# A change to a kernel

A Trainium2 kernel in raw Bass. Each change is traced through the code before it is run; then its result is given, and at the end why.

## The inputs

From the reference program:

~~~python
D_MODEL = 2048
BATCH = 1
SEQ = 256
DEPTH = 1
ALPHA = (2.0 * DEPTH) ** 0.25
BETA = (8.0 * DEPTH) ** -0.25
LN_EPS = 1e-5
RMS_EPS = 1e-5
SSD_D_INNER = 2 * D_MODEL
SSD_HEAD_DIM = 64
SSD_N_HEADS = SSD_D_INNER // SSD_HEAD_DIM
SSD_N_GROUPS = 8
SSD_HEADS_PER_GROUP = SSD_N_HEADS // SSD_N_GROUPS
SSD_D_STATE = 128
SSD_CONV_W = 4
SSD_CONV_DIM = SSD_D_INNER + 2 * SSD_N_GROUPS * SSD_D_STATE
SSD_CHUNK = 128
GLA_N_HEADS = 4
GLA_D_KEY = D_MODEL // 2
GLA_D_VALUE = D_MODEL
GLA_HEAD_K = GLA_D_KEY // GLA_N_HEADS
GLA_HEAD_V = GLA_D_VALUE // GLA_N_HEADS
GLA_GATE_RANK = 16
GLA_GATE_NORMALIZER = 16.0
GLA_CHUNK = 64
D_FF = 4 * D_MODEL
IN_SPLIT_SIZES = (SSD_D_INNER, SSD_CONV_DIM, SSD_N_HEADS, GLA_D_KEY, GLA_D_KEY, GLA_D_VALUE, GLA_D_VALUE, GLA_GATE_RANK, D_MODEL, D_MODEL)
D_IN_PROJ = SSD_D_INNER + SSD_CONV_DIM + SSD_N_HEADS + 2 * GLA_D_KEY + 2 * GLA_D_VALUE + GLA_GATE_RANK + 2 * D_MODEL
_first_inputs = first_inputs
DEPTH_2 = 2
GRID_W = 64
def setup_inputs(seed=0):
    out = dict(first_inputs(seed))
    for name, value in second_inputs(seed + 1).items():
        if name != "x":
            out[name + "_2"] = value
    return out
def setup_inputs(seed=0):
    import zlib
    import numpy as np
    out = dict(_drawn_inputs(seed))
    spreads = {}
    factors = {'norm_pre_2': 4.485,
     'norm_post_2': 6.879,
     'a_q_norm_2': 8.0,
     'a_k_norm_2': 8.0,
     'b_q_norm_2': 8.0,
     'b_kv_norm_2': 8.0,
     'c_rpb_2': 8.0}
    for name, (base, spread) in spreads.items():
        noise = np.random.default_rng([zlib.crc32(name.encode()), seed]).standard_normal(out[name].shape)
        drawn = base * np.exp(spread * noise) if base else spread * noise
        out[name] = __import__('jax').numpy.asarray(drawn.astype(out[name].dtype))
    for name, factor in factors.items():
        out[name] = (out[name] * factor).astype(out[name].dtype)
    return out
~~~

## The kernel

This version passes the check below. Parts that the changes do not touch are left out, as marked.

~~~python
from contextlib import ExitStack
import numpy as np
import concourse.bass as bass
import concourse.mybir as mybir
F32 = mybir.dt.float32
F32R = mybir.dt.float32r
ALU = mybir.AluOpType
ACT = mybir.ActivationFunctionType
AX = mybir.AxisListType.X
P = 128
S = 256
NT = S // P
# ... lines 13 to 26 left out
SSD_G, SSD_HG, SSD_P, SSD_N = 8, 8, 64, 128
SSD_H = SSD_G * SSD_HG
CONV_W = 4
CONV_T = 6
WARM, WARM_ON = 8, 9
GLA_H, GLA_K, GLA_V, GLA_C, GLA_R = 4, 256, 512, 64, 16
FF = 4 * D
ALPHA = 2.0 ** 0.25
COL_Z = 0
COL_XBC = SSD_IN
COL_BC = COL_XBC + SSD_IN
COL_DT = COL_XBC + SSD_IN + 2 * SSD_G * SSD_N
COL_Q = COL_DT + SSD_H
COL_K = COL_Q + GLA_H * GLA_K
COL_V = COL_K + GLA_H * GLA_K
COL_G = COL_V + D
COL_GK = COL_G + D
COL_GATE = COL_GK + GLA_R
N_IN = COL_GATE + 2 * D
LAYERS = 2
HD = 128
A_H, A_KV, B_H, C_H = 8, 2, 4, 4
B_QL, B_KVL, B_ROPE = 512, 256, 64
GRID = 64
ROWS = S // GRID
WIN_R, WIN_C = 8, 16
UNIT_H = 4
UW = UNIT_H * HD
QW = HD + B_ROPE
C2_AQ = 0
C2_AK = C2_AQ + A_H * HD
C2_AV = C2_AK + A_KV * HD
C2_AG = C2_AV + A_KV * HD
C2_CQ = C2_AG + A_H * HD
C2_CKV = C2_CQ + B_QL
C2_KR = C2_CKV + B_KVL
C2_BG = C2_KR + B_ROPE
C2_Q = C2_BG + B_H * HD
C2_K = C2_Q + C_H * HD
C2_V = C2_K + C_H * HD
C2_G = C2_V + C_H * HD
N_IN2 = C2_G + C_H * HD
DR = 2 * ROWS - 1
DC = 2 * WIN_C - 1
MASKED = -1.0e30
CH = SSD_HG * SSD_P
HB = SSD_HG // 2
DEC_PARTS = tuple((t, hb) for t in range(NT) for hb in range(2))
CONV_BANK = (4, 5, 6)
SSD_UPPER = 4
CHUNKS = ((0, 0), (1, 0), (0, 1), (1, 1), (2, 0), (3, 0), (2, 1), (3, 1))
HALVED = 4
RESIDUAL = (((-2, 0, True), (-1, 1, True), (0, 2, True), (1, 0, False), (2, 3, True), (3, 1, False), (4, 2, False),
             (6, 3, False)),
            ((-2, 0, True), (-2, 1, True), (-1, 2, True), (-1, 3, True), (0, 0, False), (1, 1, False), (2, 2, False),
# ... lines 82 to 88 stand in the diff
GLA_STEP = {"gk": 0, "qk": 3, "cs": 8, "att": 13, "o": 17, "out": 20}
class Tally:
    def __init__(self, nc, ctx, name, values, step=1):
        self.sem = ctx.enter_context(nc.semaphore(name))
        self.name, self.step, self.n = name, step, 0
        self.table = values.get(name)
        self.values = {}
    def __call__(self, *key):
        self.n += self.step
        self.values[key] = self.n
        return self.sem, self.step
    def __getitem__(self, key):
        key = key if isinstance(key, tuple) else (key,)
        return self.sem, 1 if self.table is None else self.table[key]
    @property
    def now(self):
        return self.sem, self.n
class Stage:
    def __init__(self, nc, ctx, name, values, engines="pe act dve"):
        made = {e: Tally(nc, ctx, f"{name}_{e}", values) for e in engines.split()}
        self.pe, self.act, self.dve, self.pool = (made.get(e) for e in ("pe", "act", "dve", "pool"))
        self.all = list(made.values())
class Block:
    def __init__(self, number, first, weight, x0, kts, n, kind, info, every):
        self.number, self.first, self.weight, self.x0, self.kts, self.n = number, first, weight, x0, kts, n
        self.kind, self.info, self.every = kind, info, every
        self.half = number % 2
        self.pieces = max(1, kts // QK)
        self.per = min(QK, kts)
        self.last = first + self.pieces - 1
        self.order, self.tiles = list(range(self.pieces)), None
        self.before, self.ends, self.flush = [], False, False
        self.halved, self.own, self.turns = {}, None, {}
    def tile(self, q, k):
        n = self.order[q] * QK + k
        return self.tiles[n] if self.tiles else self.x0 + n
    @property
    def drain_at(self):
        return min(DRAIN, self.pieces - 1)
    @property
    def store_at(self):
        return min(STORE, self.pieces - 1)
def in_turn(blocks):
    order, group = [], []
    def close():
        order.extend((b, q, (t,)) for t in range(NT) for b, q in group)
        group.clear()
    last = None
    for b in blocks:
# ... lines 138 to 175 left out
def tokens(t):
    return slice(t * P, (t + 1) * P)
# ... lines 178 to 183 left out
def schedule(i):
# ... lines 185 to 211 left out
    into(COL_BC).before = [("start",)]
    block(lambda q: w_dt(q) + w_gk(q), 0, KT, SSD_H + GLA_R, "shared_in")
    beside(into(COL_BC + BLK), "shared", at=0)
    for j in range(2, 2 * SSD_G * SSD_N // BLK):
        into(COL_BC + j * BLK)
    for g in range(SSD_G):
# ... lines 218 to 224 left out
    for g in range(SSD_G):
        sides.append((SSD_FIRST + g * SSD_PACE, "ssd", (g,)))
    at = SSD_FIRST + SSD_G * SSD_PACE
# ... lines 228 to 304 left out
def emit(nc, ctx, values, i, out):
# ... lines 306 to 324 left out
    ident = sb("ident", [P, P])
    columns = sb("columns", [P, LAYERS, KT])
    bank = [ctx.enter_context(nc.psum_tensor(f"bank{b}", [P, BLK], F32)) for b in range(8)]
# ... lines 328 to 362 left out
    load = [tally(f"load{n}", 16) for n in range(4)]
# ... lines 364 to 372 left out
    other_in = tally("other_in", 16)
    side_out = tally("side_out", 16)
    out_done = tally("out_done", 16)
    result_out = tally("result_out", 16)
    start = stage("start")
    shared = stage("shared", "pe act dve pool")
    ssd = stage("ssd")
    turned = stage("turned")
    gla = stage("gla")
    merge = stage("merge")
    total_up = stage("total", "act dve")
    edge = stage("edge")
    tail = tally("tail")
    hidden = stage("hidden", "pe act dve")
    unit = stage("unit")
    post = stage("post", "act dve")
    def both_landed(b):
        return [sent_off(c) for n in range(2) for c in [last_store(b, n)] if c is not None]
    def sent_off(c):
        return (branch_out if c.kind == "ssd_branch" else stored)[c.half][c.number]
    def last_store(b, half):
        done = [c for c in blocks[:b.number + 1] if c.half == half and c.kind in ("dram", "shared_in", "ssd_branch")]
        return done[-1] if done else None
    def store_before(b):
        return last_store(blocks[b.number - 1], b.half) if b.number else None
    def drained_by(b):
        if b.kind == "shared_in":
            return drain_act[b.number]
        return drain_dve[b.number] if b.own is None else edge.dve["sum", b.own, b.info[1], NT - 1]
    start_of = {}
    for b in blocks:
        start_of.setdefault((b.kind, *b.info), b)
    room = Room()
    xin = room(NT, D)
    room = Room()
    TAB = 10
    DT, AA, CS, EC, DW, DD = 0, 2, 4, 6, 8, 9
    tab = room(TAB, SSD_H)
    tri, ones = room(P), room(P)
    t_a, t_b, t_c = room(NT, SSD_H), room(NT, SSD_H), room(NT, SSD_H)
    alog, dt_bias = room(SSD_H), room(SSD_H)
    gt = room(TAB, SSD_HG)
    uin = room(NT, CONV_T * P)
    z = room(NT, CH)
    cw = room(CONV_T, CONV_W + 1)
    nw = room(CH)
    ut = room(CONV_T, S + CONV_W - 1)
    cv = room(CONV_T, S)
    xt = room(NT, CH)
# ... lines 422 to 431 stand in the diff
    tri64 = room(P)
    most, least = room(GLA_C), room(GLA_C)
    gnw = room(GLA_V)
    gkw = room(GLA_H, GLA_K)
    g_q, g_k, g_v, g_g = room(NT, GLA_K), room(NT, GLA_K), room(NT, GLA_V), room(NT, GLA_V)
    gk = room(NT, GLA_K)
    dk, last = room(2, 2 * NT), room(2, 2 * NT)
    osum = room(2, 1)
    att = room(NT + 1, P)
    assert room.at <= 3 * D
    room = Room(3 * D)
    s_gate, s_grow = room(NT, BLK), room(BLK)
    e1, e2, e3 = room(NT, GLA_K), room(NT, GLA_K), room(NT, GLA_K)
    g_qt, g_kt = room(2, 3 * P), room(2, S)
    g_kd, g_k2 = room(2, P), room(2, P)
    g_o = room(NT, GLA_V)
    halves = [room(NT, CH) for _ in range(2)]
    room = Room()
    total = room(NT, D)
    ln_g, ln_b = room(D), room(D)
    stats, mean_var = room(NT, 6 * NB), room(NT, 2)
    work_at = room.at
    merged = room(2, NT, BLK)
    other = room(NT, BLK)
    m_gate, m_grow = room(NT, BLK), room(BLK)
    room = Room(work_at)
    hid = room(2, NT, BLK)
    ht_early = room(HT_RING, BLK)
    junk = drained[:, :, :, :].rearrange("p a t n -> p (a t n)")
    room = Room(NT * D)
    small = room(6, 8)
    kr = room(NT, B_ROPE)
    work2 = room.at
    room = Room(NT * D)
    xr, post_g, sq2, root = room(NT, D), room(D), room(NT, NB), room(2, 1)
    hts = [ht_early, room(HT_RING, BLK)]
    hs = Room(arena.shape[1] - 2)(NT, 1)
    spare = arena[:, arena.shape[1] - 3:arena.shape[1] - 2]
    tok_of = lambda c: slice(c * GLA_C, (c + 1) * GLA_C)
    part_of = lambda c: slice((c % 2) * GLA_C, (c % 2 + 1) * GLA_C)
    heads_of = lambda a: a.rearrange("p t (h n) -> p (t h) n", n=HD)
    four = lambda a: a.rearrange("p a n -> p (a n)")[:, 0:UNIT_H * S].rearrange("p (h n) -> p h n", h=UNIT_H)
    class Grouped:
        def __init__(self):
            room = Room(work2)
            self.q, self.k, self.v, self.gate = room(NT, UW), room(NT, HD), room(NT, HD), room(NT, UW)
            self.qt, self.kt, self.pt = room(UNIT_H, S), room(1, S), room(UNIT_H, S)
            self.tmp, self.tmp2 = room(NT, UW), room(NT, UW)
            self.gq, self.gk, self.cos, self.sin = room(HD), room(HD), room(NT, HD), room(NT, HD)
# ... lines 481 to 508 left out
    def tensor():
        pe = nc.tensor
        def turn(b, source, n=4):
            for k in range(n):
                op = pe.transpose(bank[b][:, k * P:(k + 1) * P], source[:, k * P:(k + 1) * P], ident[:, :])
            return op
        def turn_input(n):
# ... lines 516 to 518 left out
            for t in range(NT):
                k = 2 * n + t
                if k >= 4:
                    pe.wait_ge(*start.dve["lo", k - 4])
                turn(4 + k % 4, xin[:, t, n * BLK:(n + 1) * BLK]).then_inc(*start.pe("turned", k))
# ... lines 524 to 528 left out
            zeros(WARM)
            turn_input(0)
            zeros(WARM_ON)
            yield
        def shared_columns(b, q):
            p = b.first + q
            r = p % SPLIT_RING
            pe.wait_ge(*split_lo[p])
            o = bank[2 * b.half][0:b.n, 0:S]
            for k in range(b.per):
                xk = b.tile(q, k)
                a, z_ = q == 0 and k == 0, q == b.pieces - 1 and k == b.per - 1
                pe.matmul(o, w_lo[:, r, k, 0:b.n], x_hi[:, xk, :], start=a, stop=False)
                pe.matmul(o, w_hi[:, r, k, 0:b.n], x_hi[:, xk, :], start=False, stop=False)
                op = pe.matmul(o, w_hi[:, r, k, 0:b.n], x_lo[:, xk, :], start=False, stop=z_)
            op.then_inc(*summed(p))
        def ssd_shared():
            yield 5
            pe.wait_ge(*drain_act[start_of["shared_in",].number])
            for t in range(NT):
                op = pe.transpose(bank[6][:, t * SSD_H:(t + 1) * SSD_H], drained[0:SSD_H, 1, 0, tokens(t)],
                                  ident[0:SSD_H, 0:SSD_H])
            pe.wait_ge(*columns_in[LAYERS - 1])
            n = LAYERS * KT
            op = pe.transpose(bank[6][:, P:P + n], drained[0:n, 1, 1, 0:P], ident[0:n, 0:n])
            op.then_inc(*shared.pe("dt"))
            yield 13
            pe.wait_ge(*shared.dve["aa"])
            pe.wait_ge(*load[0]["shared"])
            n2 = NT * SSD_H
            pe.matmul(bank[4][:, 0:n2], tri, flat(tab[:, AA:AA + 2, :]), start=True, stop=True)
            pe.wait_ge(*shared.pool["ones"])
            pe.matmul(bank[5][:, 0:n2], ones, flat(tab[:, AA:AA + 2, :]), start=True, stop=True).then_inc(
                *shared.pe("cs"))
            yield 16
            pe.wait_ge(*shared.dve["cs"])
            pe.transpose(bank[6][:, 0:P], flat(tab[:, CS:CS + 2, :]), ident[:, :]).then_inc(*shared.pe("cst"))
        def ssd_group(g):
            yield SSD_STEP["u"]
            if g == 0:
                pe.wait_ge(*shared.act["cst"])
            elif g <= SSD_UPPER:
                pe.wait_ge(*ssd.dve["lo", g - 1, NT - 1])
            else:
                pe.wait_ge(*ssd.dve["both", g - 1])
            pe.wait_ge(*load[0]["ssd", g])
            for n in (2, 0, 1):
                for c in (2 * n, 2 * n + 1):
                    for t in range(NT):
# ... lines 578 to 589 stand in the diff
                for c in range(4):
# ... lines 591 to 599 stand in the diff
                        pe.wait_ge(*ssd.dve["dec", g, t, h // HB])
# ... lines 601 to 610 stand in the diff
                for t in range(NT):
                    turn(5 + t, xt[:, t, :]).then_inc(*ssd.pe("out", g, t))
        def turned_lower():
            for n in range(4):
                for t in range(NT):
# ... lines 616 to 622 stand in the diff
            if h == 0:
                pe.wait_ge(*load[2]["low"])
                pe.wait_ge(*ssd.dve["out", SSD_G - 1])
            else:
                pe.wait_ge(*gla.act["cross", h - 1])
                pe.wait_ge(*gla.dve["att", h - 1])
            for t in range(NT):
                op = pe.matmul(bank[4][:, t * GLA_K:(t + 1) * GLA_K], lowt[0:GLA_R + 1, tokens(t)],
                               gkw[0:GLA_R + 1, h, :], start=True, stop=True)
            op.then_inc(*gla.pe("gk", h))
            yield GLA_STEP["qk"]
            pe.wait_ge(*load[0]["gla", h])
            if h:
                pe.wait_ge(*gla.dve["normed", h - 1, NT - 1])
            for src, b, name in ((g_q, 5, "q"), (g_k, 6, "k")):
                for kk in range(2):
                    for t in range(NT):
                        op = pe.transpose(bank[b][:, kk * S + t * P:kk * S + (t + 1) * P],
                                          src[:, t, kk * P:(kk + 1) * P], ident[:, :])
                op.then_inc(*gla.pe("turned_" + name, h))
            yield GLA_STEP["cs"]
            pe.wait_ge(*gla.dve["gk", h])
            for kk in range(2):
                for t in range(NT):
                    op = pe.matmul(bank[4][:, kk * S + t * P:kk * S + (t + 1) * P], gk[:, t, kk * P:(kk + 1) * P],
                                   tri64, start=True, stop=True)
            op.then_inc(*gla.pe("cs", h))
            yield GLA_STEP["att"]
            pe.wait_ge(*gla.act["left", h, 2])
            pe.wait_ge(*gla.dve["k2", h])
            for c in range(2 * NT):
                t = c // 2
                for kk in range(2):
                    pe.matmul(bank[4][part_of(c), t * P + (c % 2) * GLA_C:t * P + (c % 2 + 1) * GLA_C],
                              g_kt[:, kk, tok_of(c)], g_qt[:, kk, tok_of(c)], start=(kk == 0), stop=(kk == 1))
            for t in range(NT):
                for kk in range(2):
                    pe.matmul(bank[4][0:GLA_C, t * P + GLA_C:(t + 1) * P], g_kd[:, kk, tok_of(t)],
                              g_qt[:, kk, tok_of(2 * t + 1)], start=(kk == 0), stop=(kk == 1))
            for kk in range(2):
                later = g_qt[:, kk, P:3 * P].rearrange("p (a b) -> p a b", a=2)[:, :, 0:GLA_C]
                op = pe.matmul(bank[4][:, 2 * P:3 * P].rearrange("p (a b) -> p a b", a=2), g_k2[:, kk, :], later,
                               start=(kk == 0), stop=(kk == 1))
            op.then_inc(*gla.pe("att", h))
            yield GLA_STEP["o"]
            pe.wait_ge(*gla.dve["att", h])
            pe.wait_ge(*gla.act["cross", h])
            for t in range(NT):
                op = pe.matmul(bank[5 + t][:, :], att[:, t, :], g_v[:, t, :], start=True, stop=(t == 0))
# ... lines 672 to 684 left out
        def turn_chunk(n, m):
            c, t = CHUNKS[m]
            if m >= 4:
                pe.wait_ge(*(edge.act["ht", n, m - 4] if n else edge.dve["lo", n, m - 4]))
            pe.wait_ge(*edge.dve["y", n, m])
            turn(4 + m % 4, total[:, t, c * BLK:(c + 1) * BLK]).then_inc(*edge.pe("turned", n, m))
# ... lines 691 to 699 left out
        def turn_heads(key, source, banks, width, heads):
            for hh in range(heads):
                for t in range(NT):
                    op = pe.transpose(bank[banks[hh // 2]][0:width, (hh % 2) * S + t * P:(hh % 2) * S + (t + 1) * P],
                                      source(hh, t), ident[:, :])
            op.then_inc(*unit.pe(*key))
        def attend(key, at, parts, value, probs, pt, gate):
            yield at
            pe.wait_ge(*unit.act["kt", *key])
            for t in range(NT):
                for hh in range(UNIT_H):
                    o_ = bank[4 + 2 * t + hh // 2][:, (hh % 2) * S:(hh % 2 + 1) * S]
                    for n, (qf, kf) in enumerate(parts):
                        op = pe.matmul(o_, qf(hh)[:, tokens(t)], kf(hh), start=(n == 0), stop=(n == len(parts) - 1))
                op.then_inc(*unit.pe("scores", *key, t))
            def turn_probs(t):
                pe.wait_ge(*unit.act["exp", *key, t, 3])
                for hh in range(UNIT_H):
                    for kt in range(NT):
                        at = ((hh % 2) * NT + kt) * P
                        op = pe.transpose(bank[4 + hh // 2][:, at:at + P], probs[t][:, hh, kt * P:(kt + 1) * P],
                                          ident[:, :])
# ... lines 722 to 778 left out
        def result(b):
            if b.kind == "gla_branch":
                j = b.info[0]
                for t in range(NT):
                    if j:
                        pe.wait_ge(*merge.dve["lo", j - 1, t])
                    pe.wait_ge(*merge.dve["merged", j, t])
                    turn(6 + t, merged[:, b.half, t, :]).then_inc(*merge.pe("turned", j, t))
            if b.kind == "hidden":
                f, j = b.info
                for t in range(NT):
                    if f or j:
                        pe.wait_ge(*hidden.dve["lo", *((f, j - 1) if j else (f - 1, NB - 1)), t])
                    pe.wait_ge(*drain_dve[b.number])
                    turn(6 + t, hid[:, b.half, t, :]).then_inc(*hidden.pe("turned", f, j, t))
        def factor_ready(b, q, ts):
            k = q * QK // 4
            if b.number == 0 and q and q % 2 == 0:
                pe.wait_ge(*start.dve["lo", q + 1])
            begins = b.halved.get(0, ("", 0, 0))
            if begins[0] == "begin" and q % 2 == 0:
                pe.wait_ge(*edge.dve["lo", begins[1], CHUNKS.index((k, ts[-1]))])
            if b.kind == "sum" and b.info[1] == 0 and q % 2 == 0:
                what = b.info[0]
                if what[0] == "mix":
                    pe.wait_ge(*merge.dve["lo", k, 1])
                if what[0] == "down":
                    pe.wait_ge(*hidden.dve["lo", what[1], k, 1])
# ... lines 807 to 810 left out
            if b.kind == "ssd_branch" and b.info[0] == 0:
                k = 2 * b.order[q]
                if k < KT and k % 4 == 0:
                    pe.wait_ge(*ssd.dve["lo", k // 4, NT - 1])
                if k >= KT and k % 4 == 0:
                    pe.wait_ge(*turned.dve["lo", 2 * (k - KT) // 4 + 1])
# ... lines 817 to 820 left out
        def stream():
            beside = Beside(stages, sides)
            for b, q, ts in in_turn(blocks):
# ... lines 824 to 841 left out
                for k in range(b.per):
                    xk = b.tile(q, k)
                    for t in ts:
                        if p == 0:
                            pe.wait_ge(*((start.dve["w_lo"], start.dve["lo", 1])[t] if k == 0 else split_lo[0]))
                        a, z_ = q == 0 and k == 0, q == b.pieces - 1 and k == b.per - 1
                        o = bank[2 * b.half + t][:, 0:b.n]
                        pe.matmul(o, x_hi[:, xk, tokens(t)], w_lo[:, r, k, 0:b.n], start=a, stop=False)
                        pe.matmul(o, x_hi[:, xk, tokens(t)], w_hi[:, r, k, 0:b.n], start=False, stop=False)
                        op = pe.matmul(o, x_lo[:, xk, tokens(t)], w_hi[:, r, k, 0:b.n], start=False, stop=z_)
# ... lines 852 to 867 left out
    def scalar():
        act = nc.scalar
        A = act.activation
        def convert(p):
# ... lines 872 to 875 left out
            A(w_hi[:, p % SPLIT_RING, 0:b.per, 0:b.n], raw[:, p % RAW_RING, 0:b.per, 0:b.n], ACT.Copy).then_inc(
                *split_hi(p))
        def high(b, x0, t, n=4):
            full = bank[b][:, 0:n * P].rearrange("p (k n) -> p k n", k=n)
            return A(x_hi[:, x0:x0 + n, tokens(t)], full, ACT.Copy)
# ... lines 881 to 891 left out
        def at_start():
            act.dma_start(ident[:, :], i["identity"]).then_inc(*ident_in())
            for k in range(8):
                if k >= 2 and k % 2 == 0:
                    convert(k // 2)
                act.wait_ge(*start.pe["turned", k])
                high(4 + k % 4, 4 * (k // 2), k % 2).then_inc(*start.act("hi", k))
                if k == 0:
                    act.wait_ge(*landed[0][0])
                    A(w_hi[:, 0, 0, :], raw[:, 0, 0, :], ACT.Copy).then_inc(*start.act("w_hi"))
                if k == 1:
                    A(w_hi[:, 0, 1, :], raw[:, 0, 1, :], ACT.Copy).then_inc(*split_hi(0))
            yield
        def ssd_shared():
# ... lines 906 to 918 left out
            A(alog, alog, ACT.Exp).then_inc(*shared.act("left"))
            yield 16
            act.wait_ge(*shared.pe["cst"])
            A(flat(t_b), bank[6][:, 0:P], ACT.Copy).then_inc(*shared.act("cst"))
            act.wait_ge(*shared.act.now)
            act.dma_start(decays, flat(t_b)).then_inc(*side_out("decays"))
        def ssd_group(g):
            if g == 0:
                all_stored(start_of["dram", "proj", COL_XBC])
                act.wait_ge(*side_out["decays"])
            else:
                all_stored(start_of["dram", "proj", COL_XBC + g * BLK])
                act.wait_ge(*ssd.pe["off", g - 1])
                act.wait_ge(*ssd.dve["squares", g - 1, 0])
            act.dma_start(uin[:, :, 0:CH], proj[:, :, COL_XBC + g * CH:COL_XBC + (g + 1) * CH]).then_inc(
                *load[0]("ssd", g))
            at = COL_BC + g * P
            act.dma_start(uin[:, :, CH:CH + P], proj[:, :, at:at + P]).then_inc(*load[0]("ssd", g))
            at += SSD_G * SSD_N
            act.dma_start(uin[:, :, CH + P:CH + 2 * P], proj[:, :, at:at + P]).then_inc(*load[0]("ssd", g))
            act.dma_start(flat(cw), i["conv"][g]).then_inc(*load[0]("ssd", g))
            act.dma_start(dec.rearrange("p t h n -> p t (h n)"),
                          bass.AP(decays.tensor, g * SSD_HG * P, [[0, P], [SSD_H * P, NT], [1, SSD_HG * P]])).then_inc(
                *load[2]("ssd", g))
            def conv(tiles):
                for c in tiles:
                    act.wait_ge(*ssd.dve["conv", g, CONV_W - 1, c])
                    A(cv[:, c, :], cv[:, c, :], ACT.Silu, bias=cw[:, c, CONV_W:CONV_W + 1]).then_inc(
                        *ssd.act("conv", g, c))
            yield SSD_STEP["u"]
            for n in (2, 0, 1):
                act.wait_ge(*ssd.pe["u", g, n])
                if g == 0 and n == 2:
                    act.wait_ge(*ssd.dve["zeros"])
                A(ut[:, 2 * n:2 * n + 2, CONV_W - 1:], bank[CONV_BANK[n]][:, :].rearrange("p (a b) -> p a b", a=2),
                  ACT.Copy).then_inc(*ssd.act("u", g, n))
                act.wait_ge(*ssd.act["u", g, n])
                act.wait_ge(*load[0]["ssd", g])
                for c in (2 * n, 2 * n + 1):
                    A(cv[:, c, :], ut[:, c, 0:S], ACT.Copy, scale=cw[:, c, 0:1]).then_inc(*ssd.act("first", g, c))
            conv((4, 5))
            yield SSD_STEP["dec"]
            act.wait_ge(*load[2]["ssd", g])
            act.wait_ge(*ssd.dve["gt", g])
            for t, hb in DEC_PARTS:
                for h in range(hb * HB, (hb + 1) * HB):
                    op = A(dec[:, t, h, :], dec[:, t, h, :], ACT.Relu, bias=gt[:, CS + t, h:h + 1], scale=-1.0)
                op.then_inc(*ssd.act("lag", g, t, hb))
            for t, hb in DEC_PARTS:
# ... lines 968 to 978 stand in the diff
                act.wait_ge(*ssd.dve["out", g - 1])
            act.dma_start(z, proj[:, :, COL_Z + g * CH:COL_Z + (g + 1) * CH]).then_inc(*load[1]("ssd", g))
            act.dma_start(nw, row_of(i["ssd_norm_w"][0][g * CH:(g + 1) * CH], CH)).then_inc(*load[1]("ssd", g))
            yield SSD_STEP["x"]
            if g > SSD_UPPER:
                act.wait_ge(*side_out["heads_y", g - 1])
            elif g:
                act.wait_ge(*ssd.pe["out", g - 1, NT - 1])
            for t in range(NT):
# ... lines 988 to 995 stand in the diff
            yield SSD_STEP["off"]
            root_of(ssd, (g,), flat(ysum))
            yield SSD_STEP["out"]
            if g < SSD_UPPER:
                for t in range(NT):
                    act.wait_ge(*ssd.pe["out", g, t])
                    high(5 + t, KT + 4 * g, t).then_inc(*ssd.act("hi", g, t))
            else:
                act.wait_ge(*ssd.dve["out", g])
                act.dma_start(heads_y[:, :, g * CH:(g + 1) * CH], xt).then_inc(*side_out("heads_y", g))
        def turned_lower():
            def fetch(n):
                act.dma_start(halves[n % 2], heads_y[:, :, (SSD_UPPER + n) * CH:(SSD_UPPER + n + 1) * CH]).then_inc(
                    *half_in[n % 2](n))
            act.wait_ge(*side_out["heads_y", SSD_G - 1])
            act.wait_ge(*ssd.pe["off", SSD_G - 1])
            fetch(0)
            fetch(1)
            all_stored(start_of["dram", "proj", COL_GATE])
            gate_of(s_gate, s_grow, 0, 0)
            end = start_of["ssd_branch", 0].first
            for n in range(4):
                for t in range(NT):
                    yield LOWER_FIRST + 3 * n + t
                    m = 2 * n + t
                    act.wait_ge(*turned.pe["turned", m])
                    if t == 0:
                        act.wait_ge(*summed[end - KT // QK + 2 * n + 1])
                    high(7, 4 * n, t).then_inc(*turned.act("hi", m))
                if n + 2 < 4:
                    act.wait_ge(*turned.pe["turned", 2 * n + 1])
                    fetch(n + 2)
        def gla_begin():
            act.wait_ge(*ssd.dve["out", SSD_G - 1])
            act.wait_ge(*ssd.pe["off", SSD_G - 1])
            act.wait_ge(*side_out["heads_y", SSD_G - 1])
            act.wait_ge(*turned.dve["ones"])
            act.wait_ge(*stored[1][start_of["shared_in",].number])
            act.dma_start(lowt[0:GLA_R, :], dram["shared"][SSD_H:SSD_H + GLA_R, :]).then_inc(*load[2]("low"))
            for to, name in ((tri64, "causal64"), (most, "most64"), (least, "least64")):
                act.dma_start(to, i[name]).then_inc(*load[2]("low"))
            act.dma_start(gkw[0:GLA_R, :, :].rearrange("p h k -> p (h k)"), i["gla_gk_w"][0]).then_inc(*load[2]("low"))
            act.dma_start(gkw[GLA_R:GLA_R + 1, :, :].rearrange("p h k -> p (h k)"), i["gla_gk_b"]).then_inc(
                *load[2]("low"))
            act.dma_start(gnw, row_of(i["gla_norm_w"][0], GLA_V)).then_inc(*load[2]("low"))
            yield
        def gla_head(h):
            if h:
                act.wait_ge(*gla.dve["out", h - 1])
# ... lines 1045 to 1071 left out
            A(att[0:GLA_C, 0:NT, GLA_C:P], bank[4][0:GLA_C, 0:S].rearrange("p (t n) -> p t n", t=NT)[:, :, GLA_C:P],
              ACT.Copy).then_inc(*gla.act("inner", h))
            A(att[:, NT, :], bank[4][:, 2 * P:3 * P], ACT.Copy).then_inc(*gla.act("cross", h))
# ... lines 1075 to 1118 left out
        def sum_begins(n):
# ... lines 1120 to 1130 left out
            else:
                act.wait_ge(*edge.pe["turned", 0, 7])
                act.wait_ge(*edge.dve["y", 0, 7])
                act.wait_ge(*edge.dve["lo", 0, 7])
            for t in range(NT):
                yield
                A(total[:, t, :], total[:, t, :], ACT.Copy, scale=ALPHA).then_inc(*total_up.act("scaled", n, t))
# ... lines 1138 to 1147 left out
        def edge_stage(n):
# ... lines 1149 to 1153 left out
            def take(m):
                c, t = CHUNKS[m]
                act.wait_ge(*edge.pe["turned", n, m])
# ... lines 1157 to 1160 left out
                if m >= HT_RING:
                    act.wait_ge(*edge.dve["lo", n, m - HT_RING])
                for k in range(4):
                    part = slice(k * P, (k + 1) * P)
                    op = A(ht[:, part], bank[4 + m % 4][:, part], ACT.Copy,
# ... lines 1166 to 1168 left out
                A(x_hi[:, 4 * c:4 * c + 4, tokens(t)], ht.rearrange("p (k n) -> p k n", k=4), ACT.Copy).then_inc(
# ... lines 1170 to 1177 left out
            A(spare, ident[:, 0:1], ACT.Sqrt).then_inc(*edge.act("ready", n))
# ... lines 1179 to 1244 left out
        def out_of_banks(key, to, banks, width):
            heads = to.shape[1]
            act.wait_ge(*unit.pe[key])
            for h in range(0, heads, 2):
                n = min(2, heads - h)
                A(to[0:width, h:h + n, :], bank[banks[h // 2]][0:width, 0:n * S].rearrange("p (h n) -> p h n", h=n),
                  ACT.Copy).then_inc(*unit.act(*((key[0] + "t",) if key[0] in "qk" else (key[0],)), *key[1:]))
        def attend(key, at, probs, pt, scale, of_bias, gate, gate_col, x0):
# ... lines 1253 to 1261 left out
            def take_probs(t):
                act.wait_ge(*unit.pe["turned_probs", *key, t])
                for n in range(2):
                    A(pt[:, 2 * n:2 * n + 2, :], bank[4 + n][:, :].rearrange("p (h n) -> p h n", h=2),
                      ACT.Copy).then_inc(*unit.act("pt", *key, t))
# ... lines 1267 to 1355 left out
        def result(b):
            before = store_before(b)
            if b.kind == "shared_in":
                act.wait_ge(*summed[b.last])
                A(drained[0:b.n, b.half, 0, 0:S], bank[2 * b.half][0:b.n, 0:S], ACT.Copy).then_inc(
                    *drain_act(b.number))
            if b.kind == "dram":
# ... lines 1363 to 1367 left out
                A(drained[:, b.half, 0, 0:b.n], bank[2 * b.half][:, 0:b.n], ACT.Copy, **scaled(b)).then_inc(
                    *drain_act(b.number))
            if b.kind == "latent_in":
# ... lines 1371 to 1373 left out
                if n:
                    A(kr[:, 0, :], bank[2 * b.half][:, w:b.n], ACT.Copy, **scaled(b))
                A(x[:, 0, :], bank[2 * b.half][:, 0:w], ACT.Copy, **scaled(b)).then_inc(*drain_act(b.number))
# ... lines 1377 to 1379 left out
            if b.kind == "gla_branch":
                j = b.info[0]
                sigmoid(m_gate, 1, j)
                for t in range(NT):
                    act.wait_ge(*merge.pe["turned", j, t])
# ... lines 1385 to 1389 left out
            if b.kind == "hidden":
# ... lines 1391 to 1393 left out
                for t in range(NT):
                    act.wait_ge(*hidden.pe["turned", f, j, t])
# ... lines 1396 to 1438 left out
    def vector():
# ... lines 1440 to 1446 left out
        def lower(b, x0, t, n=4):
            full = bank[b][:, 0:n * P].rearrange("p (k n) -> p k n", k=n)
            return TT(x_lo[:, x0:x0 + n, tokens(t)], full, x_hi[:, x0:x0 + n, tokens(t)].bitcast(F32), ALU.subtract)
# ... lines 1450 to 1467 left out
        def at_start():
            dve.memset(drained[:, 1, 0, 0:P], 0.0).then_inc(*start.dve("zeros"))
            for k in range(8):
# ... lines 1471 to 1473 left out
                lower(4 + k % 4, 4 * (k // 2), k % 2).then_inc(*start.dve("lo", k))
# ... lines 1475 to 1481 left out
                        *split_lo(0))
            yield
        def ssd_shared():
            yield 9
            dve.wait_ge(*load[0]["shared"])
            dve.wait_ge(*shared.pe["dt"])
            for t in range(NT):
                TT(t_a[:, t, :], bank[6][:, t * SSD_H:(t + 1) * SSD_H], dt_bias, ALU.add).then_inc(*shared.dve("t_a", t))
            dve.tensor_copy(flat(columns[:, :, :]), bank[6][:, P:P + LAYERS * KT]).then_inc(*shared.dve("columns"))
            dve.wait_ge(*shared.dve.now)
            dts = flat(tab[:, DT:DT + 2, :])
            log1p_exp(shared, (), dts, flat(t_a), flat(t_b), flat(t_c))
            STT(dts, flat(t_a), 0.0, dts, ALU.max, ALU.add).then_inc(*shared.dve("dt"))
            dve.wait_ge(*shared.dve.now)
            dve.wait_ge(*shared.act["a"])
            for t in range(NT):
                op = STT(tab[:, AA + t, :], tab[:, DT + t, :], -1.0, alog, ALU.mult, ALU.mult)
            op.then_inc(*shared.dve("aa"))
            yield 14
            dve.wait_ge(*shared.pe["cs"])
            dve.tensor_copy(flat(tab[:, CS:CS + 2, :]), bank[4][:, 0:NT * SSD_H]).then_inc(*shared.dve("cs"))
            dve.wait_ge(*shared.dve.now)
            TT(alog, bank[5][:, 0:SSD_H], tab[:, CS, :], ALU.subtract).then_inc(*shared.dve("left"))
            dve.wait_ge(*shared.act["left"])
            TT(tab[:, DW, :], tab[:, DT, :], alog, ALU.mult).then_inc(*shared.dve("dw"))
        def ssd_group(g):
            if g == 0:
                dve.memset(ut[:, :, 0:CONV_W - 1], 0.0).then_inc(*ssd.dve("zeros"))
                dve.wait_ge(*shared.dve["dw"])
                dve.wait_ge(*shared.act["left"])
            else:
                dve.wait_ge(*ssd.pe["off", g - 1])
                dve.wait_ge(*ssd.dve.now)
                dve.wait_ge(*ssd.act["root", g - 1])
                dve.wait_ge(*ssd.act["dec", g - 1, NT - 1, 1])
            dve.tensor_copy(gt, tab[:, :, g * SSD_HG:(g + 1) * SSD_HG]).then_inc(*ssd.dve("gt", g))
            def conv(tiles):
                for c in tiles:
                    dve.wait_ge(*ssd.act["first", g, c])
                for w in range(1, CONV_W):
                    for c in tiles:
                        if w > 1:
                            dve.wait_ge(*ssd.dve["conv", g, w - 1, c])
                        STT(cv[:, c, :], ut[:, c, w:w + S], cw[:, c, w:w + 1], cv[:, c, :], ALU.mult,
                            ALU.add).then_inc(*ssd.dve("conv", g, w, c))
            yield SSD_STEP["u"]
            conv((4, 5))
            yield SSD_STEP["u"] + 1
# ... lines 1530 to 1537 stand in the diff
            dve.wait_ge(*ssd.dve.now)
            for t, hb in DEC_PARTS:
                some = dec[:, t, hb * HB:(hb + 1) * HB, :]
                dve.wait_ge(*ssd.act["dec", g, t, hb])
                TT(some, some, wide(cbm[:, t, :].unsqueeze(1), [P, HB, P]), ALU.mult).then_inc(
                    *ssd.dve("dec", g, t, hb))
            yield SSD_STEP["x"]
            for t in range(NT):
                dve.wait_ge(*ssd.act["xt", g, t])
                TT(by_head(xdt[:, t, :]), by_head(xt[:, t, :]),
                   wide(gt[:, DT + t, :].unsqueeze(2), [P, SSD_HG, SSD_P]), ALU.mult)
            TT(by_head(xw), by_head(xt[:, 0, :]), wide(gt[:, DW, :].unsqueeze(2), [P, SSD_HG, SSD_P]),
               ALU.mult).then_inc(*ssd.dve("xw", g))
            def skip(t):
                yt = xt[:, t, :]
                dve.wait_ge(*ssd.dve["xw", g])
                TT(by_head(yt), by_head(yt), wide(gt[:, DD, :].unsqueeze(2), [P, SSD_HG, SSD_P]),
                   ALU.mult).then_inc(*ssd.dve("skip", g, t))
                dve.wait_ge(*ssd.dve.now)
                dve.wait_ge(*ssd.pe["y", g, t])
                TT(yt, yt, bank[5 + t][:, :], ALU.add).then_inc(*ssd.dve("y", g, t))
                dve.wait_ge(*ssd.dve.now)
            def gated_squares(t):
                yt = xt[:, t, :]
                dve.wait_ge(*ssd.act["z", g, t])
                TT(yt, yt, z[:, t, :], ALU.mult).then_inc(*ssd.dve("gated", g, t))
                dve.wait_ge(*ssd.dve.now)
                dve.wait_ge(*ssd.pe["y", g, 1])
                dve.tensor_tensor_reduce(xdt[:, t, :], yt, yt, 1.0, 0.0, ALU.mult, ALU.add,
                                         ysum[:, t, :]).then_inc(*ssd.dve("squares", g, t))
            yield SSD_STEP["y"]
            skip(0)
            gated_squares(0)
            yield SSD_STEP["y"] + 1
            skip(1)
            yield SSD_STEP["off"]
            dve.wait_ge(*ssd.pe["off", g])
            TT(by_head(yo), by_head(bank[4][:, :]), wide(gt[:, EC + 1, :].unsqueeze(2), [P, SSD_HG, SSD_P]),
               ALU.mult).then_inc(*ssd.dve("yo", g))
            dve.wait_ge(*ssd.dve.now)
            TT(xt[:, 1, :], xt[:, 1, :], yo, ALU.add).then_inc(*ssd.dve("both", g))
            dve.wait_ge(*ssd.dve.now)
            gated_squares(1)
            dve.wait_ge(*ssd.dve.now)
            root_of(ssd, (g,), flat(ysum), flat(ysum), CH, 1e-5)
            yield SSD_STEP["off"] + 1
            dve.wait_ge(*ssd.act["root", g])
            dve.wait_ge(*load[1]["ssd", g])
            for t in range(NT):
                op = STT(xt[:, t, :], xt[:, t, :], ysum[:, t, :], nw, ALU.mult, ALU.mult)
            op.then_inc(*ssd.dve("out", g))
            if g < SSD_UPPER:
                yield SSD_STEP["out"]
                for t in range(NT):
                    dve.wait_ge(*ssd.act["hi", g, t])
                    lower(5 + t, KT + 4 * g, t).then_inc(*ssd.dve("lo", g, t))
        def turned_lower():
            for n in range(4):
                for t in range(NT):
                    yield LOWER_FIRST + 3 * n + t
                    m = 2 * n + t
                    dve.wait_ge(*turned.act["hi", m])
                    lower(7, 4 * n, t).then_inc(*turned.dve("lo", m))
        def gla_begin():
            dve.wait_ge(*ssd.dve["out", SSD_G - 1])
            dve.wait_ge(*ssd.pe["off", SSD_G - 1])
            dve.wait_ge(*side_out["heads_y", SSD_G - 1])
            dve.memset(lowt[0:GLA_R + 1, :], 1.0).then_inc(*turned.dve("ones"))
            dve.memset(att, 0.0).then_inc(*gla.dve("zeros"))
            yield
        def gla_head(h):
# ... lines 1609 to 1613 left out
            else:
                dve.wait_ge(*ssd.dve["out", SSD_G - 1])
# ... lines 1616 to 1688 left out
        def edge_stage(n):
# ... lines 1690 to 1730 left out
            def low(m):
                c, t = CHUNKS[m]
                dve.wait_ge(*edge.act["hi", n, m])
                if n == 0:
                    lower(4 + m % 4, 4 * c, t).then_inc(*edge.dve("lo", n, m))
                    return
                part = x_lo[:, 4 * c:4 * c + 4, tokens(t)]
                TT(part, hts[n - 1][:, m % HT_RING, :].rearrange("p (k n) -> p k n", k=4),
                   x_hi[:, 4 * c:4 * c + 4, tokens(t)].bitcast(F32), ALU.subtract).then_inc(*edge.dve("lo", n, m))
# ... lines 1740 to 1823 left out
        def make_skew(l):
            dve.wait_ge(*edge.pe["turned", 1 + l, 7])
# ... lines 1826 to 1959 left out
        def neighbour(l):
# ... lines 1961 to 1963 left out
            for t in range(NT):
                bt = nu.bias[:, t, :].rearrange("p (h n) -> p h n", h=C_H)
                TT(bt, bt, wide(nu.mask[:, t, :].unsqueeze(1), [P, C_H, S]), ALU.add).then_inc(
# ... lines 1967 to 1987 left out
        def result(b):
# ... lines 1989 to 2014 left out
            if b.kind == "gla_branch":
                j = b.info[0]
                sigmoid(m_gate, m_grow, 1, j)
                if j >= 2:
                    dve.wait_ge(*merge.pe["turned", j - 2, NT - 1])
# ... lines 2020 to 2028 left out
                for t in range(NT):
                    dve.wait_ge(*merge.act["hi", j, t])
                    lower(6 + t, KT + 4 * j, t).then_inc(*merge.dve("lo", j, t))
            if b.kind == "hidden":
                f, j = b.info
                if f or j >= 2:
                    dve.wait_ge(*hidden.pe["turned", *((f, j - 2) if j >= 2 else (f - 1, j + 2)), NT - 1])
# ... lines 2036 to 2041 left out
                for t in range(NT):
                    dve.wait_ge(*hidden.act["hi", f, j, t])
                    lower(6 + t, KT + 4 * j, t).then_inc(*hidden.dve("lo", f, j, t))
# ... lines 2045 to 2086 left out
    def gpsimd():
# ... lines 2088 to 2091 left out
        pool.wait_ge(*start.pe["turned", 7])
# ... lines 2093 to 2179 left out
def conv_layout(w, b):
    both = np.concatenate([w[0], b], axis=0)
    x, bc = both[:, :SSD_IN], both[:, SSD_IN:]
    x = x.reshape(CONV_W + 1, SSD_G, CONV_T - 2, P)
    bc = bc.reshape(CONV_W + 1, 2, SSD_G, P).transpose(0, 2, 1, 3)
    both = np.concatenate([x, bc], axis=2)
    return np.ascontiguousarray(both.transpose(1, 3, 2, 0).reshape(SSD_G, P, CONV_T * (CONV_W + 1)))
# ... lines 2187 to 2206 left out
~~~

## The check

Each version is built for the chip and then run in the instruction-level simulator with its race detector on. The run must end, and the outputs must be finite and agree with the reference within bounds. A version can fail by a data race, a semaphore race, a deadlock, NaN or inf, wrong values, a read of memory that it has not written, or a refusal by the build. The simulator fills memory that was never written with NaN and refuses most reads of bytes that still belong to an earlier tile.

## Change 1, to the kernel above

~~~diff
--- before.py
+++ after.py
@@ -82,7 +82,7 @@
              (3, 3, False)))
 RESULT = (0, 1, 4, 5, 2, 3, 6, 7)
 HT_RING = 3
-SSD_STEP = {"load": 0, "u": 3, "dec": 6, "bt": 8, "z": 10, "x": 12, "y": 16, "off": 19, "out": 23}
+SSD_STEP = {"load": 0, "u": 3, "dec": 6, "cb": 8, "z": 10, "x": 12, "y": 16, "off": 19, "out": 23}
 UNIT_FIRST, UNIT_PACE = 38, 22
 UNIT_STEP = {"norm": 3, "turn": 8, "turn2": 6, "scores": 10, "gate": 16}
 ATTEND = {"exp": 1, "turn0": 3, "values0": 5, "values1": 7, "out": 9}
@@ -422,10 +422,9 @@
     xdt = room(NT, CH)
     xw = room(CH)
     yo = room(CH)
-    btok = room(P)
+    cross = room(P)
     cbm = room(NT, P)
     dec = room(NT, SSD_HG, P)
-    prev = room(CH)
     ysum = room(2, 1)
     room = Room()
     lowt = room(S)
@@ -578,12 +577,14 @@
                         op = pe.transpose(bank[CONV_BANK[n]][:, (c % 2) * S + t * P:(c % 2) * S + (t + 1) * P],
                                           uin[:, t, c * P:(c + 1) * P], ident[:, :])
                 op.then_inc(*ssd.pe("u", g, n))
-            yield SSD_STEP["bt"]
+            yield SSD_STEP["cb"]
             pe.wait_ge(*ssd.act["conv", g, 5])
             pe.wait_ge(*ssd.act["u", g, 0])
             for t in range(NT):
-                pe.matmul(bank[4][:, tokens(t)], cv[:, 4, tokens(t)], cv[:, 5, tokens(t)], start=True, stop=True)
-            pe.transpose(bank[4][:, S:S + P], cv[:, 4, 0:P], ident[:, :]).then_inc(*ssd.pe("bt", g))
+                op = pe.matmul(bank[4][:, tokens(t)], cv[:, 4, tokens(t)], cv[:, 5, tokens(t)], start=True, stop=True)
+            op.then_inc(*ssd.pe("cb", g))
+            pe.matmul(bank[4][:, S:S + P], cv[:, 4, 0:P], cv[:, 5, P:2 * P], start=True, stop=True).then_inc(
+                *ssd.pe("cross", g))
             yield SSD_STEP["x"]
             pe.wait_ge(*ssd.act["conv", g, 3])
             for t in range(NT):
@@ -591,9 +592,7 @@
                     op = pe.transpose(bank[5 + t][:, c * P:(c + 1) * P], cv[:, c, tokens(t)], ident[:, :])
                 op.then_inc(*ssd.pe("x", g, t))
             yield SSD_STEP["y"]
-            pe.wait_ge(*ssd.act["btok", g])
             pe.wait_ge(*ssd.dve["xw", g])
-            pe.matmul(bank[7][:, :], btok, xw, start=True, stop=True).then_inc(*ssd.pe("state", g))
             for t in range(NT):
                 for h in range(SSD_HG):
                     if h % HB == 0:
@@ -601,10 +600,8 @@
                     op = pe.matmul(bank[5 + t][:, h * SSD_P:(h + 1) * SSD_P], dec[:, t, h, :],
                                    xdt[:, t, h * SSD_P:(h + 1) * SSD_P], start=True, stop=True)
                 op.then_inc(*ssd.pe("y", g, t))
-            yield SSD_STEP["off"]
-            pe.wait_ge(*ssd.act["prev", g])
-            pe.wait_ge(*ssd.dve["cbm", g])
-            pe.matmul(bank[4][:, :], cv[:, 5, P:2 * P], prev, start=True, stop=True).then_inc(*ssd.pe("off", g))
+            pe.wait_ge(*ssd.act["cross", g])
+            pe.matmul(bank[4][:, :], cross, xw, start=True, stop=True).then_inc(*ssd.pe("off", g))
             if g < SSD_UPPER:
                 yield SSD_STEP["out"]
                 pe.wait_ge(*ssd.dve["out", g])
@@ -616,7 +613,8 @@
                     yield LOWER_FIRST + 3 * n + t
                     m = 2 * n + t
                     pe.wait_ge(*half_in[n % 2][n])
-                    pe.wait_ge(*turned.dve["lo", m - 1] if m else ssd.act["prev", SSD_G - 1])
+                    if m:
+                        pe.wait_ge(*turned.dve["lo", m - 1])
                     turn(7, halves[n % 2][:, t, :]).then_inc(*turned.pe("turned", m))
         def gla_head(h):
             yield GLA_STEP["gk"]
@@ -968,11 +966,11 @@
                 some = dec[:, t, hb * HB:(hb + 1) * HB, :]
                 act.wait_ge(*ssd.act["lag", g, t, hb])
                 A(some, some, ACT.Exp, scale=-1.0).then_inc(*ssd.act("dec", g, t, hb))
-            yield SSD_STEP["bt"]
+            yield SSD_STEP["cb"]
             conv((0, 1, 2, 3))
-            act.wait_ge(*ssd.pe["bt", g])
+            act.wait_ge(*ssd.pe["cross", g])
             act.wait_ge(*ssd.dve["cbm", g])
-            A(btok, bank[4][:, S:S + P], ACT.Copy).then_inc(*ssd.act("btok", g))
+            A(cross, bank[4][:, S:S + P], ACT.Copy).then_inc(*ssd.act("cross", g))
             yield SSD_STEP["z"]
             all_stored(start_of["dram", "proj", COL_Z + g * BLK])
             if g:
@@ -988,8 +986,6 @@
                 act.wait_ge(*ssd.pe["x", g, t])
                 A(xt[:, t, :], bank[5 + t][:, :], ACT.Copy).then_inc(*ssd.act("xt", g, t))
             yield SSD_STEP["y"]
-            act.wait_ge(*ssd.pe["state", g])
-            A(prev, bank[7][:, :], ACT.Copy).then_inc(*ssd.act("prev", g))
             act.wait_ge(*load[1]["ssd", g])
             for t in range(NT):
                 A(z[:, t, :], z[:, t, :], ACT.Silu).then_inc(*ssd.act("z", g, t))
@@ -1530,8 +1526,8 @@
             conv((0, 1))
             yield SSD_STEP["u"] + 2
             conv((2, 3))
-            yield SSD_STEP["bt"]
-            dve.wait_ge(*ssd.pe["bt", g])
+            yield SSD_STEP["cb"]
+            dve.wait_ge(*ssd.pe["cb", g])
             for t in range(NT):
                 op = TT(cbm[:, t, :], bank[4][:, t * P:(t + 1) * P], tri, ALU.mult)
             op.then_inc(*ssd.dve("cbm", g))
~~~

### Trace

1. Inventory, in the diff's order.
   - `SSD_STEP`: key "bt" becomes "cb", still 8.
   - Rooms: `btok` becomes `cross` (P columns). `prev` (512 columns) goes, so `ysum` moves down 512.
   - PE step 8: the two C·B matmuls into bank 4 columns 0:256 now increment `ssd.pe("cb", g)`. The transpose into columns 256:384 becomes a matmul that increments `ssd.pe("cross", g)`.
   - PE step "y": the wait on `btok` and the state matmul into bank 7 go. The step "off" yield and the waits on `prev` and `cbm` go. The off matmul follows the y matmuls behind a wait on `ssd.act["cross", g]`.
   - `turned_lower` on PE: for m = 0 the wait on `prev` goes.
   - ACT step 8: waits on `pe["cross"]` and `dve["cbm"]`, then copies bank 4 columns 256:384 into `cross`.
   - ACT step "y": the wait on `state` and the copy to `prev` go.
   - DVE step 8: waits on `pe["cb", g]` instead of `pe["bt", g]`.

2. Is the algebra the same? Before, `btok` was [s, n] for tokens 0:128, the state was sum over s of B[n,s]·xw[s,:], and off was sum over n of C[n,t]·state[n,:]. Now lhsT is `cv[:, 4, 0:P]` = [n, s] and rhs is `cv[:, 5, P:2 * P]` = [n, t], so the output is [s, t] = sum over n of B[n,s]·C[n,t]. The second product has lhsT `cross` [s, t] and rhs `xw` [s, 512], giving [t, 512]. It is the same sum reassociated. No mask is needed, because chunk 0 wholly precedes chunk 1. Shapes are 128×128 by 128×512, one bank, with `start=True, stop=True`. The values hold.

3. Are the operands written first? `cv[:, 4]` and `cv[:, 5]` come from ACT's Silu in `conv((4, 5))`. PE waits on `ssd.act["conv", g, 5]`, which ACT increments after channel 4's. `cross` is filled by ACT before its own increment, and `xw` is waited for by `pe.wait_ge(*ssd.dve["xw", g])` before the y loop. Both are covered.

4. Bank 4 at step 8, group 0. The PE order is: CB matmul t=0 to columns 0:128; CB matmul t=1 to columns 128:256 with the increment "cb"; then the cross matmul to columns 256:384 with the increment "cross". Bank 4 is 512 fp32 columns, so all three outputs lie in one 2 KiB bank, over all four quadrants.
   DVE now runs `dve.wait_ge(*ssd.pe["cb", g])` and then `TT(cbm[:, t, :], bank[4][:, t * P:(t + 1) * P], tri, ALU.mult)`. Does anything make the cross matmul finish before this read, or start after it? "cb" fires when the second CB matmul completes. The cross matmul is next on the PE queue with no wait in front of it, so it may be writing while DVE reads. DVE waits on nothing that the cross matmul increments. PE does not wait on `cbm` before it.
   The old code had one increment, on the last of the three writes, so all PE writes to bank 4 were over before DVE began. That protection is gone.

5. Do disjoint columns excuse it? DVE reads columns 0:256 and PE writes 256:384, so no byte overlaps. The Trainium skill's PSUM page puts the collision at bank × quadrant, not address: a TensorE write against a VectorE read in one bank and quadrant raises `PSUM_COLLISION` even at disjoint columns, and readers mostly get wrong data. Its rule is to guard with semaphores by bank. ACT's side still follows that rule with `act.wait_ge(*ssd.dve["cbm", g])` before reading other columns of bank 4. PE against DVE has no such edge. The same pair recurs for g = 3 and g = 7.

6. Could an indirect edge exist? Before step 8 the last PE wait is on `ssd.act["u", g, 0]`, which is about an earlier use of the bank. DVE's earlier work, `conv((2, 3))`, depends on ACT's `first` copies, none of which follow the cross matmul. If DVE is late the cycles may not coincide, but that is timing and not order.

7. The off matmul's early position. It overwrites bank 4 columns 0:512. ACT's `cross` increment comes after ACT waited on `cbm` and finished its own read, so waiting on `ssd.act["cross", g]` covers both readers. The dropped direct wait on `cbm` is replaced by that chain. DVE reads bank 4 for `yo` after `pe["off", g]`. Group g+1 reuses bank 4 only after `dve["lo", g]` or `dve["both", g]`, and both follow `yo`.

8. Does the move form a cycle? PE at step 16 waits on ACT's step-8 copy, which needs `pe["cross"]` and `dve["cbm"]`, both from step 8. None needs the PE's y or off. ACT's later "y" work needs only `load[1]`. No cycle appears.

9. Reuse of `cross`, `xw`, `cv` and `dec` in group g+1. ACT begins with `act.wait_ge(*ssd.pe["off", g - 1])` and DVE has the same line, so PE's last reads (dec by y, then cross and xw by off) are done. MATMULs complete in program order, so off covers y. `squares` for t=0 still waits on `pe["y", g, 1]` before writing over `xdt`.

10. Bank 7 and `turned_lower`. With the state matmul gone, the SSD section no longer writes bank 7. Its earlier user is the start, whose last reader is `start.dve["lo", 7]`; PE waits on `start.dve["lo", q + 1]` in block 0, which reaches 7 at q = 6 if the block has that trip. The constant QK is in left-out lines. For m = 1 to 7 the previous `lo` guards bank 7.

11. `ysum` at its new place. Adding the rooms, `dec` ends at column 13184, so `ysum` sits at 13184:13186. `halves[1]` spans 13056:14080 and held the old place too. Its fetch follows `side_out["heads_y", SSD_G - 1]`, issued after `dve["out", 7]` has read `ysum`. The moved bytes are safe.

12. Weighing: the algebra, the early off, buffer reuse and layout close. What stays open is the DVE read of bank 4 beside the unordered PE cross matmul in the same bank. The program orders that pair nowhere, in any of the eight groups. The forecast is a race report for a PSUM bank conflict, first in group 0. The residual chance of passing is that the detector compares only bytes or that timing keeps the two apart.

Verdict before the run: it fails with a data race (chance of passing: 13 in 100).

### Result

The version failed with a data race.

~~~text
PsumBankConflict: PSUM bank conflict (core 0): DVE READ(bank4) and the earlier PE WRITE(bank4) both use PSUM bank 4, partitions 0-31, and nothing orders them: the earlier instruction is PE instruction #778 and engine DVE is only synchronized with PE instructions through #777.
Prior Instruction I-2906 :  PE Matmult out=[dt.float32@bank4_set+256:[[512, 128], [1, 128]]] in=[dt.float32@arena_set+7552:[[14080, 128], [1, 128]], dt.float32@arena_set+7168:[[14080, 128], [1, 128]]] start_tensor_calc=True stop_tensor_calc=True tile_size=(128, 128) tile_position=(0, 0)  update:S[ssd_pe]++1
Current Instruction I-21958 : DVE TensorTensor wait:S[ssd_pe]>=4 out=[dt.float32@arena_set+10880:[[14080, 128], [1, 128]]] in=[dt.float32@bank4_set:[[512, 128], [1, 128]], dt.float32@arena_set+640:[[14080, 128], [1, 128]]] op=AluOpType.mult 
~~~

## Trying a fix

Step 4 found this fault. PE #778 is the cross matmul at `bank4_set+256`; the `TensorTensor` of DVE waits only for `ssd_pe` 4, the "cb" increment of #777. The repair must make DVE wait for the last PE write, "cross", count 5 in group 0.

~~~diff
--- before.py
+++ after.py
@@ -1528,5 +1528,5 @@
             conv((2, 3))
             yield SSD_STEP["cb"]
-            dve.wait_ge(*ssd.pe["cb", g])
+            dve.wait_ge(*ssd.pe["cross", g])
             for t in range(NT):
                 op = TT(cbm[:, t, :], bank[4][:, t * P:(t + 1) * P], tri, ALU.mult)
~~~

DVE now starts its reads of bank 4 after all three PE writes, in every group. ACT still follows `cbm`, and its `cross` increment holds back the off matmul, so no cycle arises: the cross matmul waits on nothing of this step from DVE. The "cb" increment is left without a waiter, which the cumulative count allows. The remaining risk is a second fault from the early off matmul, the dropped waits or the moved `ysum`; the printed waits cover each. Chance of passing: 86 in 100.

The patched version passed the check.

The run confirms that one wait closes the bank 4 conflict, and no second fault showed; the patched version was not run on a chip. The patch cures the fault. It gives up the overlap of DVE's mask multiply with the third matmul, and leaves "cb" without a waiter. "The repair must make DVE wait for the last PE write" says too much: PE could instead wait for `ssd.dve["cbm", g]` before the cross matmul, which also orders the pair.

## Why change 1 failed

The deciding rule is in the Trainium skill's PSUM page: guard by bank × quadrant, not address. In the kernel before the change the one increment, "bt", sat on the transpose, the last of the three writes, so DVE's wait covered all of them.

A chip would be exposed too: the skill page measured TensorE write against VectorE read in one bank × quadrant as `PSUM_COLLISION`, disjoint columns included, with mostly wrong reads. Whether the two would overlap in time here is not run.

The trace in hindsight. The forecast was right. Steps 4 and 5 decided it and hold. The layout in step 11 recounts: `dec` ends at 13184 and `halves[1]` is 13056:14080; the message's 10880 for `cbm` and 7168 and 7552 for `cv` fit the same sum. Step 10 left QK open, but the order does not need it. For m = 0 PE still waits on `half_in`, whose fetch ACT issues after `side_out["heads_y", SSD_G - 1]`. That store waits for `dve["out", 7]`, which follows `start.dve["lo", 7]` in DVE's queue. The patched version, which still lacks the `prev` wait and has the early off matmul, passed. The first result settles step 12's doubt: for two different engines in one PSUM bank the detector compares bank, partitions and missing order, not bytes.

To carry over. When a semaphore increment moves earlier in a run of TensorE writes to one PSUM bank, check every access by another engine to the same bank and quadrant against each write after the increment, even where the columns are disjoint. Either the access waits for that write, or the write waits for the access.
